# A change to a kernel

A Trainium2 kernel in raw Bass. Each change is traced through the code before it is run; then its result is given, and at the end why.

## The inputs

From the reference program:

~~~python
D_MODEL = 1024
BATCH = 1
SEQ = 512
DEPTH = 1
MLSTM_HEADS = 4
MLSTM_HEAD_DIM = D_MODEL // MLSTM_HEADS
MLSTM_WIDTH = MLSTM_HEADS * MLSTM_HEAD_DIM
MLSTM_CONV = 4
MLSTM_CHUNK = 128
ATTN_GROUPS = ((128, 1), (512, 4), (2048, 16))
ATTN_HEADS_PER_GROUP = 8
ATTN_HEAD_DIM = 64
ATTN_N_GROUPS = len(ATTN_GROUPS)
ATTN_HEADS = ATTN_N_GROUPS * ATTN_HEADS_PER_GROUP
ATTN_WIDTH = ATTN_HEADS * ATTN_HEAD_DIM
ATTN_OUT = ATTN_HEADS_PER_GROUP * ATTN_HEAD_DIM
ATTN_BLOCK = 128
N_BUCKETS = 32
MAX_DISTANCE = 2048
D_FF = -(-8 * D_MODEL // (3 * 256)) * 256
EPS = 1e-6
IN_SIZES = (MLSTM_WIDTH, MLSTM_WIDTH, MLSTM_WIDTH, 2 * MLSTM_HEADS, MLSTM_WIDTH,
            ATTN_WIDTH, ATTN_WIDTH, ATTN_WIDTH, 2 * D_MODEL)
IN_WIDTH = sum(IN_SIZES)
GLA_HEADS = 4
GLA_DK = 128
GLA_DV = 256
GLA_GATE_RANK = 16
GLA_TAU = 16.0
GLA_CHUNK = 64
NSA_HEADS = 8
NSA_GROUPS = 2
NSA_REP = NSA_HEADS // NSA_GROUPS
NSA_DH = 64
NSA_CMP_LEN = 32
NSA_CMP_STRIDE = 16
NSA_SLC_LEN = 64
def setup_inputs(seed=0):
    out = dict(first_inputs(seed))
    for name, value in second_inputs(seed + 1).items():
        if name != "x":
            out[name + "_2"] = value
    return out
def setup_inputs(seed=0):
    import zlib
    import numpy as np
    out = dict(_drawn_inputs(seed))
    spreads = {}
    factors = {'conv_b': 5.586, 'mlstm_norm_g': 4.632, 'nsa_cmp_pe_k_2': 29.98, 'norm_ffn_g': 3.435}
    for name, (base, spread) in spreads.items():
        noise = np.random.default_rng([zlib.crc32(name.encode()), seed]).standard_normal(out[name].shape)
        drawn = base * np.exp(spread * noise) if base else spread * noise
        out[name] = jnp.asarray(drawn.astype(out[name].dtype))
    for name, factor in factors.items():
        out[name] = (out[name] * factor).astype(out[name].dtype)
    return out
~~~

## The kernel

This version passes the check below. Parts that the changes do not touch are left out, as marked.

~~~python
import itertools
import numpy as np
import concourse.bass as bass
from concourse import mybir
from contextlib import ExitStack
D = 1024
S = 512
DFF = 2816
NR = 3
NW = 3
FFN_PARTS = [(0, 8), (8, 16), (16, 22)]
LAST_K = 16
# ... lines 13 to 23 left out
for _name, _n in [("mix_g", 8), ("conv_w", 64), ("conv_b", 16), ("mnorm", 8), ("ffn_g", 8), ("final_g", 8),
                  ("pre2", 8), ("post2", 8), ("fpre2", 8), ("fpost2", 8), ("balpha", 4), ("glag", 2),
# ... lines 26 to 43 left out
def unit_order():
    u = []
    def add(name, j, k0=0, k=8):
# ... lines 47 to 72 left out
    def head(h, between):
# ... lines 74 to 76 left out
        for i, (n, j) in enumerate(own):
# ... lines 78 to 121 left out
AT = {(n, j, k0): i for i, (n, j, k0, nk) in enumerate(UNITS)}
# ... lines 123 to 141 left out
    slot, before, holder, h = {}, {}, [None] * (2 * NW), 0
# ... lines 143 to 157 left out
        for key, at, reader in chunks:
# ... lines 159 to 165 left out
def place_raw():
    order, user, slot, before = list(range(NR)), {}, {}, {}
    for i, (name, j, k0, nk) in enumerate(UNITS):
# ... lines 169 to 184 left out
    def next(self, *name):
        self.n += self.by
        self.named(*name)
        return self.sem, self.by
# ... lines 189 to 193 left out
    def wait_ge(self, sem, value):
        if sem is not None and self.passed.get(id(sem), 0) < value:
            self.passed[id(sem)] = value
            self.eng.wait_ge(sem, value)
# ... lines 198 to 200 left out
class Order:
    def __init__(self):
        self.ring, self.taken, self.turn = [0, 1, 2, 3], 0, 0
        self.holder, self.bank, self.before, self.later = {}, {}, {}, []
        self.turns_apart, self.gates_held, self.fresh, self.steps = False, True, None, []
    def hold(self, bank, *key):
        self.bank[key], self.before[key] = bank, self.holder.get(bank)
# ... lines 208 to 232 left out
    x_tokens = o_tokens = tok_products = tok_square = tok_gain = tok_root = tok_final = tok_out = none
# ... lines 234 to 243 left out
                    quarter(e, it, self.q)
                    if self.q == 3:
                        evict(e, it)
                    self.q += 1
                    return
            elif it[0] == "decay":
                e.decay(it[1], 0)
                e.later.append(("decay", it[1], 1))
            self.work.pop(0)
            self.q = 0
    def quarters(self, n):
        for _ in range(n):
            self.step()
            self.done += 1
    def __call__(self, w=1):
        self.acc += w * self.total / self.points
        while self.done < int(self.acc + 1e-6):
            self.step()
            self.done += 1
    def drain(self, last=False):
        while self.work:
            self.step()
        if last:
            flush_all(self.e)
def settle(e):
    if e.fresh is not None:
        e.activate(e.fresh)
    e.fresh = None
def decays_on(e):
    while e.steps:
        e.decay_exp(*e.steps.pop(0))
def flush(e, turns=True):
    settle(e)
    now = sorted(e.later, key=lambda x: x[0] != "unit")
    e.later = []
    for what, i, part in now:
        if what == "unit":
            name = UNITS[i][0]
            if name in TOKENS and part == turned_in(name):
                if not turns or (name == "small2" and e.gates_held):
                    e.later.append((what, i, part))
                    continue
                e.turn_bank("tokens", i)
            e.after(i, part)
            if part < PARTS.get(name, 1):
                e.later.append(("unit", i, part + 1))
        elif what == "decay":
            e.decay(i, part)
            e.steps.append((i, part))
            if part < 1:
                e.later.append(("decay_on", i, part + 1))
        elif what == "decay_on":
            e.later.append(("decay", i, part))
        elif what == "log_sigmoids_on":
            e.later.append(("log_sigmoids", i, part))
        elif what == "log_sigmoids":
            e.log_sigmoids_end(i)
            if i == 0:
                e.decay(0, 0)
                e.steps.append((0, 0))
                e.later.append(("decay", 0, 1))
            if i < 3:
                e.later.append(("log_sigmoids_on" if i else "log_sigmoids", i + 1, 1))
        elif what == "yg" and part:
            e.later.append(("yg", i, part - 1))
        elif what == "yg":
            e.split_yg(i)
        elif what == "final":
            e.final_norm(i)
            if i < 7:
                e.later.append(("final", i + 1, 1))
def flush_all(e):
    while e.later:
        flush(e)
def post_parts(name, j):
    if name == "post2" and j == 0:
        return ((0, 0, 256), (1, 256, 512))
    return ((0, 0, 512),)
def ahead(e, i):
    if i + 2 < len(UNITS):
        e.split(i + 2)
    settle(e)
    decays_on(e)
    if i + 5 < len(UNITS):
        e.load(i + 5)
def quarter(e, i, q):
    if q == 0:
        ahead(e, i)
        e.sum_bank("sum", i)
    e.products(i, range(2 * q, 2 * q + 2))
    if q % 2:
        flush(e, not e.turns_apart)
def evict(e, i):
    e.evict(i)
    if UNITS[i][0] == "gr":
        e.fresh = i
    if UNITS[i][0] in PARTS or UNITS[i][:1] + UNITS[i][2:3] == ("down", 16):
        e.later.append(("unit", i, 1))
def unit(e, i):
    nk = UNITS[i][3]
    ahead(e, i)
    e.sum_bank("sum", i)
    if nk == 6:
        e.products(i, range(6))
    else:
        e.products(i, range(nk // 2))
        flush(e, not e.turns_apart)
        e.products(i, range(nk // 2, nk))
    flush(e, not e.turns_apart)
    evict(e, i)
def lead(e, a, norm, last=True):
    b, c = a + 1, a + 2
    if norm == "n3":
        return lead_two(e, a)
    for q in range(4):
        if q == 0:
            ahead(e, a)
            e.sum_bank("sum", a)
        if q == 3:
            e.turn_bank("mean", norm)
            e.mean(norm)
        e.products(a, range(2 * q, 2 * q + 2))
        if q % 2:
            flush(e)
        if q == 0:
            e.sum_bank("sum", b)
        e.products(b, range(2 * q, 2 * q + 2))
        if q % 2:
            flush(e)
    ahead(e, b)
    quarter(e, c, 0)
    quarter(e, c, 1)
    e.norm_root(norm)
    evict(e, a)
    flush_all(e)
    evict(e, b)
    quarter(e, c, 2)
    quarter(e, c, 3)
    if last:
        evict(e, c)
def lead_post(e, a):
    b, c, d = a + 1, a + 2, a + 3
    for i in (a, b, c):
        e.sum_bank("sum", i)
    for k in range(4):
        for i in (a, b, c):
            e.hi_products(i, k)
        for i in (a, b, c):
            e.lo_products(i, k)
    for k in (4, 5):
        for i in (a, b, c):
# ... lines 395 to 434 left out
    for norm in ("n3", "n4"):
# ... lines 436 to 530 left out
    at = 9
# ... lines 532 to 572 left out
def attention_blocks(e):
    items = [(hp, b) for hp in range(4) for b in range(4)]
    at, e.turns_apart = unit_of("qa", 1), True
    for m, (hp, b) in enumerate(items):
# ... lines 577 to 647 left out
    at = unit_of("gate" + sfx)
# ... lines 649 to 670 left out
def ffn_pairs(e, sfx, at):
# ... lines 672 to 674 left out
    for n, (kind, i, x) in enumerate(steps):
# ... lines 676 to 683 left out
    for n, (kind, i, x) in enumerate(steps):
# ... lines 685 to 738 left out
def last(e):
# ... lines 740 to 747 left out
    for d in (0, 1):
        e.sum_bank("tok", d)
# ... lines 750 to 773 left out
    for d in (0, 1):
        e.tok_final(d)
# ... lines 776 to 778 left out
    at = unit_of("small2")
# ... lines 780 to 851 left out
def nsa(e):
    e.enter_nsa()
    at = unit_of("mg")
# ... lines 855 to 887 left out
    for m, it in enumerate(items):
# ... lines 889 to 953 left out
def program(e):
# ... lines 955 to 961 left out
    post(e, "post2")
# ... lines 963 to 965 left out
def build(nc, xT_d, wst_d, con_d, col_d, relb_d, oh_d, wa2_d, w1_d, w2_d, out_d, scr_d, mx_d):
# ... lines 967 to 972 left out
    with ExitStack() as ctx:
# ... lines 974 to 978 left out
        HL = sb("HL", [128, 8, 512], r32)
        AH = sb("AH", [128, 8, 512], r32)
        AL = sb("AL", [128, 8, 512], r32)
# ... lines 982 to 988 left out
        PS = ctx.enter_context(nc.psum_tensor("PS", [128, 8, 512], f32))
        RB = sb("RB", [128, 512])[:, :]
        VT = sb("VT", [128, 512])
        GT = sb("GT", [128, 96])
# ... lines 993 to 999 left out
        def at(*name):
            return reached[name] if counted else reached.get(name, (None, 0))
        counted = False
        unit_sum = signal("unit_sum")
# ... lines 1004 to 1010 left out
        dve_done = {n: signal("dve_" + n) for n in ("norm", "mlstm", "attn", "ffn", "gla", "nsa")}
# ... lines 1012 to 1019 left out
        out_done = [signal(f"out_done{i}", 16) for i in range(2)]
        gain_in, gates_in, small_in = signal("gain_in", 16), signal("gates_in", 16), signal("small_in", 16)
        V = A = T = G = S = Mute()
# ... lines 1023 to 1140 left out
        SUMS = {"n1": parts(13836, *[512] * 8), "n2": [SS0[:, 0:512], SS0[:, 512:1024], SS1[:, 0:512]],
                "n3": parts(0, 512, 512, 512), "n4": parts(1536, 512, 512, 512), "post2": parts(0, 512, 512, 512),
                "last": [plain("HH", n, LAST_S) for n in range(4)]}
        TMP = {"post2": parts(nsa_at + 8192, 512, 512, 512, 512)}
        SRC = {"post2": NM3}
        ON_DVE = {"post2": (0, 1)}
        LT = [plain("HL", n, LAST_S) for n in range(4)] + [plain("HH", n, LAST_S) for n in range(4, 8)]
        OG, SQT = [plain("HL", 4 + d) for d in (0, 1)], [plain("HL", 6 + d) for d in (0, 1)]
        XTK, GB = [plain("AL", 6 + d) for d in (0, 1)], [plain("AH", 6 + d) for d in (0, 1)]
        TS = GT[:, 0:8]
# ... lines 1151 to 1193 left out
        def two_sums(norm):
            return (0, 7) if norm == "post2" else (0,)
# ... lines 1196 to 1204 left out
                return kd, heads_of(kdt[j % 2])
            if name == "gv":
                return vtm, heads_of(gv[j // 2 % 2])[:, :, j % 2 * 128:j % 2 * 128 + 128]
            return vtm, heads_of({"vs": NVS, "vw": NVW}[name])
        class Sync(Order):
            def start(s):
                for g, (j, n) in enumerate(((0, 1), (1, 1), (2, 2), (4, 2), (6, 2))):
                    d = S.dma_start(XT[:, j:j + n, :], xT_d[:, j:j + n, :])
                    d.then_inc(*x_in[g].next("x", g))
                    if g < 2:
                        s.load(g)
                    if g == 1:
                        S.dma_start(WG, wst_d[2, :, 0:292]).then_inc(*gates_in.next("gates"))
                s.load(3)
                S.dma_start(tab[0:32, :], relb_d).then_inc(*table_in.next("tab"))
                S.dma_start(oh[0:33, :], oh_d).then_inc(*table_in.next("oh"))
                s.load(4)
                n = CON["big"]
                S.dma_start(C[:, n:NCON], con_d[:, n:NCON]).then_inc(*con_rest_in.next("con_rest"))
            def load(s, i):
                name, j, k0, nk = UNITS[i]
                if name == "small2":
                    sp.wait_ge(*at("prod", unit_of("up", 20), 6))
                    S.dma_start(WS, wst_d[i, :, 0:624]).then_inc(*small_in.next("small"))
                    return
                for key in R_BEFORE[i]:
                    sp.wait_ge(*at(*key))
                d = S.dma_start(raw(i)[:, 0:nk * 128], wst_d[i, :, 0:nk * 128])
                d.then_inc(*raw_in[R_SLOT[i]].next("raw", i))
            def store_vectors(s):
                sp.wait_ge(*at("free", "vector", 2))
                d = S.dma_start(scr_d.rearrange("g h i -> h g i"), vecs[0:24, :].rearrange("p (g i) -> p g i", g=3))
                d.then_inc(*vector_out.next("vectors"))
            def load_max(s, hs):
                sp.wait_ge(*at("max_out"))
                for h in hs:
                    if h == 2:
                        sp.wait_ge(*at("gate_m"))
                    elif h == 3:
                        sp.wait_ge(*at("columns_turned"))
                    row = bass.AP(mx_d.tensor, mx_d.offset + 512 * h, [[0, 128], [1, 512]])
                    S.dma_start(MX[h], row).then_inc(*max_in[h].next("max", h))
            def enter_attention(s):
                sp.wait_ge(*at("vectors"))
                sp.wait_ge(*at("summed", 3, 3))
            def load_bias(s, hp):
                if hp > 1:
                    sp.wait_ge(*at("free", "qk", hp - 2, 3, 0))
                for i in (0, 1):
                    for g, a, n in ((2, 0, 128), (1, 128, 128), (0, 256, 256)):
                        src = bass.AP(scr_d.tensor, scr_d.offset + (g * 32 + 2 * hp + i) * 384, [[1, 128], [1, n]])
                        d = S.dma_start(BI[hp % 2][:, 512 * i + a:512 * i + a + n], src)
                        d.then_inc(*bias_in[hp % 2].next("bias", hp, i, g))
            def attention_softmax(s, hp, b):
                if b == 3 and hp < 2:
                    s.load_bias(hp + 2)
            def enter_gla(s):
                sp.wait_ge(*at("free", "sum", unit_of("down", 0, 16)))
                for g in LS_ROWS[:3]:
                    S.dma_start(wa2[g:g + 16, :], wa2_d).then_inc(*wa2_in.next("wa2", g))
                S.dma_start(w2s, w2_d).then_inc(*w2_in.next("w2"))
            def compress_load(s):
                sp.wait_ge(*at("across", 3, 1))
                for c in (0, 1):
                    S.dma_start(W1[c], w1_d[c]).then_inc(*w1_in.next("w1", c))
            def enter_last(s):
                sp.wait_ge(*at("unit", unit_of("down2", 7, 0)))
                for d in (0, 1):
                    S.dma_start(GB[d], wst_d[len(UNITS), :, 512 * d:512 * d + 512]).then_inc(*gain_in.next("gain", d))
            def last_out(s, p):
                sp.wait_ge(*at("x", "last", 2 * p))
                sp.wait_ge(*at("x", "last", 2 * p + 1))
# ... lines 1277 to 1288 stand in the diff
                for n in range(WARM_START):
                    T.matmul(PS[:, 7, 0:256], VT[:, 0:128], VT[:, 0:256], start=True, stop=True)
            def keep_warm(s, n):
                pe.wait_ge(*at("free", *s.holder[4]))
                for _ in range(n):
                    T.matmul(PS[:, 4, 0:256], ident(), con("ba", 0, 256), start=True, stop=True)
            def free(s, *key):
                if s.before[key]:
                    pe.wait_ge(*at("free", *s.before[key]))
            def products(s, i, ks):
                name, j, k0, nk = UNITS[i]
                XH, XL, x = moving(name, k0)
                out = PS[:, s.bank["sum", i], :]
                for k in ks:
                    wh, wl = weight(WH, i, k), weight(WL, i, k)
                    if k == 0:
                        s.free("sum", i)
                        pe.wait_ge(*at("lo", i))
                    pe.wait_ge(*at(x, "lo", k))
                    T.matmul(out, wh, XH[:, k, :], start=k == 0, stop=False)
                    T.matmul(out, wh, XL[:, k, :], start=False, stop=False)
                    m = T.matmul(out, wl, XH[:, k, :], start=False, stop=k == nk - 1)
                    if k == nk - 1:
                        m.then_inc(*unit_sum.next("unit", i))
            def gates_products(s, r):
                b = s.bank["gates",]
                pe.wait_ge(*at("gates", "scaled"))
                for k in range(4 * r, 4 * r + 4):
                    pe.wait_ge(*at("x", (0, 1, 2, 2, 3, 3, 4, 4)[k]))
                    o = k % 4 * 32
                    t = T.matmul(PS[o:o + 32, b, :], WG[:, 32 * k:32 * k + 32], XT[:, k, :], start=r == 0, stop=r == 1)
                if r:
                    t.then_inc(*pe_done["mlstm"].next("gates", "sum"))
            def small_products(s, r):
                b = s.bank["small",]
                if r == 0:
                    s.free("small")
                    pe.wait_ge(*at("small", "scaled"))
                for k in (2 * r, 2 * r + 1):
                    pe.wait_ge(*at("free", "sum", unit_of("down", k, 16)))
                    o = k % 2 * 64
                    t = T.matmul(PS[o:o + 64, b, :], WS[:, 64 * k:64 * k + 64], XT[:, k, :], start=r == 0, stop=r == 3)
                if r == 3:
                    t.then_inc(*pe_done["gla"].next("small", "sum"))
            def small_select(s, i):
                s.free("sum", i)
                pe.wait_ge(*at("free", "small"))
                t = T.matmul(PS[0:112, s.bank["sum", i], :], WS[:, 512:624], small_sums, start=True, stop=True)
                t.then_inc(*unit_sum.next("unit", i))
            def gates_select(s):
                s.free("sum", 2)
                pe.wait_ge(*at("free", "gates"))
                t = T.matmul(PS[0:36, s.bank["sum", 2], :], WG[:, 256:292], gate_sums, start=True, stop=True)
                t.then_inc(*unit_sum.next("unit", 2))
            def hi_products(s, i, k):
                name, j, k0, nk = UNITS[i]
                XH, XL, x = moving(name, k0)
                out = PS[:, s.bank["sum", i], :]
                if k == 0:
                    s.free("sum", i)
                    pe.wait_ge(*at("lo", i))
                pe.wait_ge(*at(x, "hi", k))
                T.matmul(out, weight(WH, i, k), XH[:, k, :], start=k == 0, stop=False)
                T.matmul(out, weight(WL, i, k), XH[:, k, :], start=False, stop=False)
            def lo_products(s, i, k):
                name, j, k0, nk = UNITS[i]
                XH, XL, x = moving(name, k0)
                pe.wait_ge(*at(x, "lo", k))
                T.matmul(PS[:, s.bank["sum", i], :], weight(WH, i, k), XL[:, k, :], start=False, stop=False)
            def pair_products(s, sfx, i, c):
                key, o = {0: (("sum_z", i), 0), 1: (("sum", i), 0), 2: (("sum", i + 1), 256), 3: (("sum", i + 1), 0),
                          4: (("sum_z", i), 256), 5: (("sum", i), 256), 6: (("sum_w", i), 0)}[c]
                out = PS[:, s.bank[key], o:o + 256]
# ... lines 1362 to 1376 left out
            def fold(s, norm):
# ... lines 1378 to 1380 left out
                for n in two_sums(norm):
                    pe.wait_ge(*(at("sq", norm, 7, 0) if n else at("acc", norm, 6 if len(two_sums(norm)) > 1 else 7)))
                    src = sums(norm, n)
                    for q in range(4):
                        if n == 7 and q == 2:
                            pe.wait_ge(*at("sq", norm, 7))
# ... lines 1387 to 1389 left out
            def mean(s, norm):
# ... lines 1391 to 1393 left out
                for n in ns:
                    pe.wait_ge(*(at("sq", norm, 7) if n else at("acc", norm, 6 if len(ns) > 1 else 7)))
# ... lines 1396 to 1425 left out
            def o_tokens(s, d):
                b = s.bank["tok", d]
                s.free("tok", d)
# ... lines 1429 to 1432 left out
            def tok_products(s, d, ks):
                out = PS[:, s.bank["tok", d], :]
                for k in ks:
# ... lines 1436 to 1440 left out
                    if k == 5:
                        m.then_inc(*unit_sum.next("tok", d))
# ... lines 1443 to 1649 left out
            def nsa_scores(s, it):
# ... lines 1651 to 1657 left out
                for m, br in enumerate(branches):
                    for x, (q, k) in enumerate(((QNH[i % 2], KNH[br]), (QNH[i % 2], KNL[br]), (QNL[i], KNH[br]))):
# ... lines 1660 to 1691 left out
            def nsa_out(s, it, last):
# ... lines 1693 to 1697 left out
                for m, br in enumerate(branches):
# ... lines 1699 to 1713 left out
        class Scalar(Order):
# ... lines 1715 to 1739 left out
            def square(s, norm, n, src, scale=1.0):
# ... lines 1741 to 1743 left out
                t.then_inc(*act_done["norm"].next("sq", norm, n))
# ... lines 1745 to 1808 left out
            def evict(s, i):
# ... lines 1810 to 1831 left out
                elif name == "out2":
                    act.wait_ge(*at("unit", i))
                    if j < 7:
                        s.square("post2", j, PS[:, s.bank["sum", i], :])
# ... lines 1836 to 1838 left out
                    act.wait_ge(*at("acc", "post2", 5))
                    for h in (0, 1):
                        t = A.activation(sums("post2", j)[:, 256 * h:256 * h + 256],
                                         PS[:, s.bank["sum", i], 256 * h:256 * h + 256], ACT.Square)
                        t.then_inc(*act_done["norm"].next(*(("sq", "post2", j) if h else ("sq", "post2", j, 0))))
# ... lines 1844 to 1984 left out
                    for m in range(len(branches)):
                        P = NS[x][:, 512 * hd + m * W:512 * hd + (m + 1) * W]
                        t = A.activation(P, P, ACT.Exp, bias=NST[x][:, 0, hd, m:m + 1], accum_out=NST[x][:, 1, hd, m:m + 1])
                    t.then_inc(*act_done["nsa"].next("p", it, hd))
            def few_scores(s, it):
                i = it[0]
                act.wait_ge(*at("free", "sum", unit_of("nq", i)))
                if i > 1:
                    act.wait_ge(*at("scored", (i - 2, *NSA_PARTS[-1])))
                A.activation(QNH[i % 2], NQ[i], ACT.Copy, scale=1.0).then_inc(*act_done["nsa"].next("q_hi", i))
            def few_exp(s, it):
                act.wait_ge(*at("below", it))
                A.activation(Sc, Sc, ACT.Exp).then_inc(*act_done["nsa"].next("p", it))
            def nsa_turn(s, it, hd):
                n = len(it[2]) * (it[1] + 1) * 128
                if hd == 0:
                    act.wait_ge(*at("p_turned", it, hd))
                    t = A.activation(NPT[:, 0:n], PS[:, s.bank["nturn", it, hd], 0:n], ACT.Copy, scale=1.0)
                    t.then_inc(*act_done["nsa"].next("free", "nturn", it, hd))
            def few_turn(s, it, hd):
                act.wait_ge(*at("p_turned", it, hd))
                t = A.activation(NPC[0:31, 512 * hd:512 * hd + 512], PS[0:31, s.bank["nturn", it, hd], :], ACT.Copy,
                                 scale=1.0)
                t.then_inc(*act_done["nsa"].next("free", "nturn", it, hd))
            def keep_yn(s, i):
                act.wait_ge(*at("pv", i))
                t = A.activation(NQ[i], PS[:, s.bank["npv", i], :], ACT.Copy, scale=1.0)
                t.then_inc(*act_done["nsa"].next("free", "npv", i))
            def split_yn(s, j):
                act.wait_ge(*at("free", "npv", j))
                act.wait_ge(*at("unit", unit_of("pg", 7)))
                t = A.activation(HH[:, j, :], NQ[j], ACT.Copy, scale=1.0)
                t.then_inc(*act_done["nsa"].next("yn", "hi", j))
            def post_factor(s, name):
                act.wait_ge(*at("folded", name))
                t = A.activation(RC[:, 4:8], PS[:, s.bank["fold", name], 0:4], ACT.Sqrt, bias=col("eps"))
                t.then_inc(*act_done["norm"].next("free", "fold", name))
            def enter_last(s):
                A.activation(RC[:, 15:16], RC[:, 12:13], ACT.Sqrt)
            def last_fold(s):
                act.wait_ge(*at("folded", "last"))
                t = A.activation(RC[:, 4:7], PS[:, s.bank["last_fold",], 0:3], ACT.Sqrt, bias=col("eps"))
                t.then_inc(*act_done["norm"].next("free", "last_fold"))
            def tok_root(s):
                act.wait_ge(*at("tok_bias"))
                act.wait_ge(*at("sq", "tok", 1))
                t = A.activation(TS[:, 3:4], TS[:, 1:2], ACT.Sqrt, bias=TS[:, 2:3], scale=1.0 / D)
                t.then_inc(*act_done["norm"].next("tok_sqrt"))
            def post_next(s, name, j):
                if name == "post2":
                    if j in ON_DVE[name]:
                        for x, a, b in post_parts(name, j):
                            act.wait_ge(*at("x", name, j, x))
                            t = A.activation(HH[:, j, a:b], XT[:, j, a:b], ACT.Copy, scale=col("fpre2", j))
                            t.then_inc(*act_done["norm"].next("h4", "hi", j, x))
                        act_done["norm"].named("h4", "hi", j)
                    else:
                        act.wait_ge(*at("x", name, j))
                        s.scaled_hi("h4", HH, j, XT[:, j, :], col("fpre2", j))
                    t = A.activation(SN3[:, j, :], XT[:, j, :], ACT.Square, scale=1.0)
                    t.then_inc(*act_done["norm"].next("sq", "n5", j))
            def last_evict(s, j):
                act.wait_ge(*at("free", "last", j))
                if j > 3:
                    act.wait_ge(*at("acc", "last", j - 3))
                t = A.activation(last_square(j), OT2[:, j, 0:LAST_S], ACT.Square)
                t.then_inc(*act_done["norm"].next("sq", "last", j))
            def x_tokens(s, d):
                act.wait_ge(*at("x_tok", d))
                t = A.activation(XTK[d], PS[:, s.bank["x_tok", d], :], ACT.Copy, scale=1.0)
                t.then_inc(*act_done["norm"].next("free", "x_tok", d))
            def tok_square(s, d):
                act.wait_ge(*at("tok", d))
# ... lines 2058 to 2066 stand in the diff
                V.memset(VT[:, :], 0.0).then_inc(*dve_done["norm"].next("warm_tile"))
                dve.wait_ge(*at("col"))
                V.tensor_tensor(GG, COL[:, COLS["final_g"]:COLS["final_g"] + 8], GG, ALU.mult).then_inc(
                    *dve_done["norm"].next("gg"))
                for j in range(8):
                    dve.wait_ge(*at("x", (0, 1, 2, 2, 3, 3, 4, 4)[j]))
                    s.scaled_lo("h1", HH, HL, j, XT[:, j, :], col("mix_g", j))
                    if j < 2:
                        s.split(j)
                    elif j % 2:
                        for n in (j - 2, j - 1) if j < 7 else (5, 6, 7):
                            dve.wait_ge(*at("sq", "n1", n))
                            if n > 1:
                                dve.wait_ge(*at("acc", "n1", n - 1))
                            t = V.tensor_tensor(sums("n1", 0), sums("n1", 0), sums("n1", n), ALU.add)
                            t.then_inc(*dve_done["norm"].next("acc", "n1", n))
                V.memset(xc[:, 0:4], 0.0).then_inc(*dve_done["mlstm"].next("conv_start"))
            def scaled_lo(s, x, XH, XL, j, src, g):
                dve.wait_ge(*at(x, "hi", j))
                t = V.scalar_tensor_tensor(out=XL[:, j, :], in0=src, scalar=g, in1=f(XH[:, j, :]), op0=ALU.mult,
                                           op1=ALU.subtract)
                t.then_inc(*dve_done["norm"].next(x, "lo", j))
            def rest_of(s, x, XH, XL, j, src):
                dve.wait_ge(*at(x, "hi", j))
                t = V.tensor_tensor(XL[:, j, :], src, f(XH[:, j, :]), ALU.subtract)
                t.then_inc(*dve_done["norm"].next(x, "lo", j))
            def split(s, i):
                n = UNITS[i][3] * 128
                if lo_on_pool(i):
                    return
                if UNITS[i][0] == "small2":
                    dve.wait_ge(*at("small"))
                    w = WS[:, 0:512].rearrange("p (k c) -> p k c", k=8)
                    t = V.tensor_tensor(w, w, wide(GG, 64), ALU.mult)
                    t.then_inc(*dve_done["gla"].next("small", "scaled"))
                    return
                dve.wait_ge(*at("raw", i))
                dve.wait_ge(*at("hi", i))
                t = V.tensor_tensor(whole(WL, i, n), raw(i)[:, 0:n], f(whole(WH, i, n)), ALU.subtract)
                t.then_inc(*weight_lo.next("lo", i))
            def chunk_add(s, i, c):
                if c in (None, 0, 1, 3):
                    return
                r1, r2 = raw(i), raw(i + 1)
                if c == 2:
                    dve.wait_ge(*at("raw", i + 1))
                    t = V.tensor_tensor(r2[:, 0:512], r2[:, 0:512], r2[:, 512:1024], ALU.add)
                elif c == 4:
                    dve.wait_ge(*at("added", i, 2))
                    dve.wait_ge(*at("lo", i, 0))
                    t = V.tensor_tensor(r1[:, 0:512], r1[:, 0:512], r2[:, 0:512], ALU.subtract)
                elif c == 5:
                    dve.wait_ge(*at("added", i, 4))
                    dve.wait_ge(*at("lo", i, 1))
                    t = V.tensor_tensor(r1[:, 512:1024], r1[:, 512:1024], r1[:, 0:512], ALU.add)
                else:
                    dve.wait_ge(*at("added", i, 4))
                    dve.wait_ge(*at("lo", i, 3))
                    t = V.tensor_tensor(r2[:, 512:1024], r2[:, 512:1024], r1[:, 0:512], ALU.add)
                t.then_inc(*dve_done["ffn"].next("added", i, c))
            def chunk_lo(s, i, c):
                if c is None:
                    return s.split(i)
                if c in LO_ON_POOL:
                    return
                dve.wait_ge(*at("hi", i, c))
                t = V.tensor_tensor(chunk(WL, i, c), raw_chunk(i, c), f(chunk(WH, i, c)), ALU.subtract)
                t.then_inc(*weight_lo.next("lo", i, c))
            def forms_x(s, sfx, m):
                g = "fpre2" if sfx else "ffn_g"
                dve.wait_ge(*at("free", "spread", "n5" if sfx else "n2"))
                if m:
                    dve.wait_ge(*at("forms", "lo", sfx, m - 1, 0))
# ... lines 2140 to 2211 left out
            def post_sum(s, ns):
                for n in ns:
                    dve.wait_ge(*at("sq", "n5", n))
# ... lines 2215 to 2227 left out
            def evict(s, i):
# ... lines 2229 to 2319 left out
                elif name == "out2":
                    dve.wait_ge(*at("sq", "post2", j))
# ... lines 2322 to 2674 left out
            def nsa_scale(s, it):
# ... lines 2676 to 2682 left out
                for hd in (0, 1):
                    for m, br in enumerate(branches):
# ... lines 2685 to 2698 left out
                V.tensor_tensor(S3, S3, wide(few_max, 31), ALU.subtract).then_inc(
                    *dve_done["nsa"].next("below", it))
                i = it[0]
                dve.wait_ge(*at("q_hi", i))
                V.tensor_tensor(QNL[i], NQ[i], f(QNH[i % 2]), ALU.subtract).then_inc(
                    *dve_done["nsa"].next("q_lo", i))
            def few_scale(s, it):
                S3, g = Sc.rearrange("p (m k) -> p m k", m=8), GT[:, 3 * it[0]:3 * it[0] + 1]
                m01 = con("m01")
                dve.wait_ge(*at("p", it))
                V.tensor_reduce(few_sum, S3, AX, ALU.add).then_inc(*dve_done["nsa"].next("sum", it))
                dve.wait_ge(*at("sum", it))
                V.reciprocal(few_sum, few_sum).then_inc(*dve_done["nsa"].next("inverse", it))
                dve.wait_ge(*at("inverse", it))
                dve.wait_ge(*at("free", "tokens", unit_of("small2")))
                V.tensor_tensor(few_sum.rearrange("p (d n) -> p d n", d=2), few_sum.rearrange("p (d n) -> p d n", d=2),
                                bass.AP(g.tensor, g.offset, [list(g.ap[0]), [12, 2], [24, 4]]), ALU.mult).then_inc(
                    *dve_done["nsa"].next("few_share", it))
                V.tensor_tensor(Sc.rearrange("p (d k) -> p d k", d=2), Sc.rearrange("p (d k) -> p d k", d=2),
                                bass.AP(m01.tensor, m01.offset, [list(m01.ap[0]), [0, 2], [1, 124]]), ALU.mult).then_inc(
                    *dve_done["nsa"].next("few_masked", it))
                dve.wait_ge(*at("few_masked", it))
                V.tensor_tensor(S3, S3, wide(few_sum, 31), ALU.mult).then_inc(
                    *dve_done["nsa"].next("p_scaled", it))
            def nsa_turn(s, it, hd):
                n = len(it[2]) * (it[1] + 1) * 128
                if hd == 1:
                    dve.wait_ge(*at("p_turned", it, hd))
                    t = V.tensor_copy(NPT[:, 512:512 + n], PS[:, s.bank["nturn", it, hd], 0:n])
                    t.then_inc(*dve_done["nsa"].next("free", "nturn", it, hd))
            def rest_yn(s, j):
                s.rest_of("yn", HH, HL, j, NQ[j])
            def post_norm(s, name, j):
                dve.wait_ge(*at("factor", name))
                if j > 3:
                    dve.wait_ge(*at("x", name, j - 4))
                for x, a, b in post_parts(name, j):
                    t = V.scalar_tensor_tensor(out=TMP[name][j % 4][:, a:b], in0=SRC[name][:, j, a:b],
                                               scalar=col(name, j), in1=PS[:, s.bank["factor", name], a:b],
                                               op0=ALU.mult, op1=ALU.mult)
                    t.then_inc(*dve_done["norm"].next("post", name, j, x))
                dve_done["norm"].named("post", name, j)
                if j == 7:
                    dve_done["norm"].named("free", "factor", name)
            def post_next(s, name, j):
                if name == "post2":
                    dve.wait_ge(*at("x", name, j))
                    s.scaled_lo("h4", HH, HL, j, XT[:, j, :], col("fpre2", j))
            def last_evict(s, j):
                dve.wait_ge(*at("last", j))
                dve.wait_ge(*at("free", "sum", unit_of("down2", j, 8)))
                x = OT2[:, j, 0:LAST_S]
                t = V.tensor_tensor(x, x, PS[:, s.bank["last", j], 0:LAST_S], ALU.add)
                t.then_inc(*bank_read.next("free", "last", j))
            def last_fold(s):
                dve.wait_ge(*at("sq", "last", 7))
                dve.wait_ge(*at("acc", "last", 6))
                acc = last_square(0)
                t = V.tensor_tensor(acc, acc, last_square(7), ALU.add)
                t.then_inc(*dve_done["norm"].next("acc", "last", 7))
                dve.wait_ge(*at("free", "last_fold"))
                V.reciprocal(RC[:, 0:3], RC[:, 4:7]).then_inc(*dve_done["norm"].next("root", "last"))
            def last_norm(s, j):
                dve.wait_ge(*at("last_factor"))
                dve.wait_ge(*at("free", "last", j))
                t = V.scalar_tensor_tensor(out=LT[j], in0=OT2[:, j, 0:LAST_S], scalar=col("fpost2", j),
                                           in1=PS[:, s.bank["last_factor",], 0:LAST_S], op0=ALU.mult, op1=ALU.mult)
                t.then_inc(*dve_done["norm"].next("post", "last", j))
            def last_add(s, j):
                if j > 5:
                    x = XT[:, j, 0:LAST_S]
                    dve.wait_ge(*at("post", "last", j))
# ... lines 2771 to 2777 stand in the diff
                if d == 0:
                    t = V.tensor_scalar(TS[:, 2:3], TS[:, 0:1], 1.0 / D, EPS, ALU.mult, ALU.add)
                    t.then_inc(*dve_done["norm"].next("tok_bias"))
            def tok_root(s):
                dve.wait_ge(*at("tok_sqrt"))
                V.reciprocal(TS[:, 4:5], TS[:, 3:4]).then_inc(*dve_done["norm"].next("root", "tok"))
            def tok_final(s, d):
# ... lines 2785 to 2795 stand in the diff
                        dve.wait_ge(*at("post", name, j, x))
                        V.tensor_tensor(XT[:, j, a:b], XT[:, j, a:b], TMP[name][j % 4][:, a:b], ALU.add).then_inc(
                            *dve_done["norm"].next("x", name, j, x))
                    dve_done["norm"].named("x", name, j)
        class Pool(Order):
            def start(s):
                G.memset(r3, 1.0).then_inc(*pool_done["mlstm"].next("gate_one"))
                pool.wait_ge(*at("col"))
                pool.wait_ge(*at("gates"))
                w = WG[:, 0:256].rearrange("p (k c) -> p k c", k=8)
                t = G.tensor_tensor(w, w, wide(col("mix_g", 0, n=8), 32), ALU.mult)
                t.then_inc(*pool_done["mlstm"].next("gates", "scaled"))
            def add_up(s, norm, n):
                if n in two_sums(norm):
                    return
                acc = sums(norm, 0)
                pool.wait_ge(*at("sq", norm, n))
                if n > 1:
                    pool.wait_ge(*at("acc", norm, n - 1))
                t = G.tensor_tensor(acc, acc, sums(norm, n), ALU.add)
                t.then_inc(*pool_done["norm"].next("acc", norm, n))
            def split(s, i):
                n = UNITS[i][3] * 128
                if not lo_on_pool(i):
                    return
                pool.wait_ge(*at("raw", i))
                pool.wait_ge(*at("hi", i))
                t = G.tensor_tensor(whole(WL, i, n), raw(i)[:, 0:n], f(whole(WH, i, n)), ALU.subtract)
                t.then_inc(*weight_lo_pool.next("lo", i))
            def chunk_lo(s, i, c):
                if c is None:
                    return s.split(i)
                if c not in LO_ON_POOL:
                    return
                pool.wait_ge(*at("hi", i, c))
                t = G.tensor_tensor(chunk(WL, i, c), raw_chunk(i, c), f(chunk(WH, i, c)), ALU.subtract)
                t.then_inc(*weight_lo_pool.next("lo", i, c))
            def forms_lo(s, sfx, m):
                a = 1792 * m
                pool.wait_ge(*at("forms", "hi", sfx, m))
                t = G.tensor_tensor(TL[sfx][:, a + 1024:a + 1792], TF[:, 1024:1792],
                                    f(TH[sfx][:, a + 1024:a + 1792]), ALU.subtract)
                t.then_inc(*pool_done["ffn"].next("forms", "lo", sfx, m, 1))
            def after(s, i, p):
                name, j, k0, nk = UNITS[i]
                if name == "down":
                    s.add_up("n3", j)
                    s.add_up("n4", j)
            def evict(s, i):
                name, j, k0, nk = UNITS[i]
                if name in ("out", "out2"):
                    s.add_up({"out": "n2", "out2": "post2"}[name], j)
                elif name in ("gate", "gate2"):
                    pool.wait_ge(*at("free", "spread", norm_of(name)))
                    pool.wait_ge(*at("silu", i))
                    t = G.tensor_tensor(ffn_tile(name, j, 1), ffn_tile(name, j, 0), RB, ALU.mult)
                    t.then_inc(*pool_done["ffn"].next("silu2", i))
                elif name == "gk":
                    pool.wait_ge(*at("free", "sum", i))
                    pool.wait_ge(*at("decay_kd", j))
                    pool.wait_ge(*at(*(("free", "tokens", unit_of("gk", j - 1)) if j else ("turned", unit_of("small2")))))
                    G.tensor_tensor(kd, kx, EKD[j % 2], ALU.mult).then_inc(*pool_done["gla"].next("kd", j))
            def rms(s, dst, src, scale, done, *name):
                G.tensor_scalar(dst, src, scale, EPS, ALU.mult, ALU.add).then_inc(*done.next(*name, "mean"))
                pool.wait_ge(*at(*name, "mean"))
                G.tensor_tensor(dst, dst, col("nhalf", 0, n=dst.shape[1]), ALU.pow).then_inc(*done.next(*name))
            def numerators(s, h):
                pool.wait_ge(*at("aggr", h))
                s.rms(rs_m, var, 1.0, pool_done["mlstm"], "rs_m", h)
            def gla_outs(s, h):
                pool.wait_ge(*at("squared", h))
                s.rms(gst[:, 8:12], gst[:, 0:4], 1.0 / 256, pool_done["gla"], "rs_g", h)
            def last_evict(s, j):
                if 0 < j < 7:
                    pool.wait_ge(*at("sq", "last", j))
# ... lines 2871 to 2873 left out
                    G.tensor_tensor(acc, acc, last_square(j), ALU.add).then_inc(*pool_done["norm"].next("acc", "last", j))
# ... lines 2875 to 2885 left out
        sp = pe = act = dve = pool = Waits(Mute())
        for engine in (Sync, Tensor, Scalar, Vector, Pool):
# ... lines 2888 to 2891 left out
        V, A, T, G, S = nc.vector, nc.scalar, nc.tensor, nc.gpsimd, nc.sync
        sp, act, pool, dve, pe = Waits(S), Waits(A), Waits(G), Waits(V), Waits(T)
# ... lines 2894 to 2909 left out
def constant_tables():
# ... lines 2911 to 2928 left out
    for g, (win, dil, step) in enumerate(((128, 1, 1), (512, 4, 4), (2048, 16, 4))):
# ... lines 2930 to 2965 left out
def pack_units(inputs):
# ... lines 2967 to 2969 left out
    m = {n: w_in[:, pts[i]:pts[i + 1]] for i, n in enumerate(names)}
    pts = np.cumsum([0, 512, 512, 1024, 1024, 16, 512, 128, 128, 128, 128, 128, 128, 24, 1024, 1024])
    names = ["gq", "gk", "gv", "gr", "al", "nq_", "kc", "vc", "ks", "vs", "kw", "vw", "gt", "mg", "mn"]
    m.update({n: w_in2[:, pts[i]:pts[i + 1]] for i, n in enumerate(names)})
# ... lines 2974 to 2983 left out
    for i, (name, j, k0, nk) in enumerate(order):
# ... lines 2985 to 2996 left out
def pack_cols(inputs):
# ... lines 2998 to 3009 left out
    put("post2", inputs["norm_mix_post_2"][0])
# ... lines 3011 to 3025 left out
def kernel(**inputs):
# ... lines 3027 to 3041 left out
    for i, k in enumerate(("nsa_cmp_w2_k_2", "nsa_cmp_w2_v_2")):
# ... lines 3043 to 3060 left out
~~~

## The check

Each version is built for the chip and then run in the instruction-level simulator with its race detector on. The run must end, and the outputs must be finite and agree with the reference within bounds. A version can fail by a data race, a semaphore race, a deadlock, NaN or inf, wrong values, a read of memory that it has not written, or a refusal by the build. The simulator fills memory that was never written with NaN and refuses most reads of bytes that still belong to an earlier tile.

## Change 1, to the kernel above

~~~diff
--- before.py
+++ after.py
@@ -1277,12 +1277,12 @@
                 o = out_d[:, 2 * LAST_S * p:2 * LAST_S * (p + 1)].rearrange("p (j t) -> p j t", j=2)
                 S.dma_start(o, XT[:, 2 * p:2 * p + 2, 0:LAST_S]).then_inc(*out_done[0].next("out", p))
             def tok_out(s, d):
-                o = 3072 + 512 * d
-                sp.wait_ge(*at("tok_final", d, 0))
-                S.dma_start(out_d[:, o:o + 256], OG[d][:, 0:256]).then_inc(*out_done[0].next("out", "tok", d, 0))
+                if d == 0:
+                    sp.wait_ge(*at("tok_final", d))
+                    S.dma_start(out_d[:, 3072:3584], OG[d]).then_inc(*out_done[0].next("out", "tok", d))
             def finish(s):
-                sp.wait_ge(*at("out", "tok", 1, 0))
-                sp.wait_ge(*at("out", "tok", 1, 1))
+                sp.wait_ge(*at("out", "tok", 0))
+                sp.wait_ge(*at("out", "tok", 1))
         class Tensor(Order):
             def start(s):
                 pe.wait_ge(*at("warm_tile"))
@@ -2058,9 +2058,9 @@
                 t = A.activation(SQT[d], PS[:, s.bank["tok", d], :], ACT.Square, accum_out=TS[:, d:d + 1])
                 t.then_inc(*act_done["norm"].next("sq", "tok", d))
             def tok_out(s, d):
-                o = 3072 + 512 * d + 256
-                act.wait_ge(*at("tok_final", d, 1))
-                A.dma_start(out_d[:, o:o + 256], OG[d][:, 256:512]).then_inc(*out_done[1].next("out", "tok", d, 1))
+                if d == 1:
+                    act.wait_ge(*at("tok_final", d))
+                    A.dma_start(out_d[:, 3584:4096], OG[d]).then_inc(*out_done[1].next("out", "tok", d))
         class Vector(Order):
             def start(s):
                 V.memset(RC[:, 12:13], 0.0).then_inc(*dve_done["norm"].next("awake"))
@@ -2771,7 +2771,7 @@
                     t = V.tensor_tensor(x, x, LT[j], ALU.add)
                     t.then_inc(*dve_done["norm"].next("x", "last", j))
             def tok_gain(s, d):
-                dve.wait_ge(*at("sq", "tok", d))
+                dve.wait_ge(*(at("tok", d) if d else at("sq", "tok", d)))
                 dve.wait_ge(*at("gain", 1))
                 t = V.tensor_tensor(OG[d], PS[:, s.bank["tok", d], :], GB[d], ALU.mult)
                 t.then_inc(*dve_done["norm"].next("tok_gain", d))
@@ -2785,11 +2785,9 @@
                 dve.wait_ge(*at("root", "tok"))
                 dve.wait_ge(*at("free", "x_tok", d))
                 dve.wait_ge(*at("tok_gain", d))
-                for x, a in enumerate((0, 256)):
-                    o = OG[d][:, a:a + 256]
-                    t = V.scalar_tensor_tensor(out=o, in0=o, scalar=TS[:, 4:5], in1=XTK[d][:, a:a + 256],
-                                               op0=ALU.mult, op1=ALU.add)
-                    t.then_inc(*dve_done["norm"].next("tok_final", d, x))
+                t = V.scalar_tensor_tensor(out=OG[d], in0=OG[d], scalar=TS[:, 4:5], in1=XTK[d], op0=ALU.mult,
+                                           op1=ALU.add)
+                t.then_inc(*dve_done["norm"].next("tok_final", d))
             def post_add(s, name, j):
                 if j in ON_DVE[name]:
                     for x, a, b in post_parts(name, j):
~~~

### Trace

1. The hunks, in order.
 - Sync `tok_out`: one DMA of `OG[0]` to `out_d[:, 3072:3584]` on `out_done[0]`, only for d = 0. It replaces a 256-column half for each d.
 - Sync `finish`: waits on ("out","tok",0) and ("out","tok",1) instead of (1,0) and (1,1).
 - Scalar `tok_out`: one DMA of `OG[1]` to `out_d[:, 3584:4096]` on `out_done[1]`, only for d = 1.
 - Vector `tok_gain`: for d = 1 the wait becomes ("tok",1) instead of ("sq","tok",1). It touches PSUM bank `s.bank["tok", 1]` and `OG[1]`.
 - Vector `tok_final`: one 512-column instruction per d and one name ("tok_final", d), in place of two halves.

2. Output coverage. Before, d = 0 covered 3072:3328 and 3328:3584, and d = 1 covered 3584:3840 and 3840:4096. After, 3072:3584 and 3584:4096. The same 1024 columns are written once each, and `OG[d]` is 512 wide, since `tok_gain` writes it from the 512-column `PS[:, s.bank["tok", d], :]`. Shapes match on both DMAs.

3. Names and counts. Is any old name still waited for? ("tok_final", d, x) was read only by the two `tok_out` methods in the printed lines, and both now ask for ("tok_final", d), which `t.then_inc(*dve_done["norm"].next("tok_final", d))` sets. Two increments on `dve_done["norm"]` disappear, but values come from `next`, which recounts in the first pass over the engines, so later values are not fixed constants. `finish` asks for ("out","tok",0), set by Sync, and ("out","tok",1), set by Scalar. Both are issued exactly once for d = 0 and 1. No wait is left without a producer.

4. Shared DMA semaphore. `out_done[0]` also carries the `last_out` DMAs. Can the wait in `finish` be met early by a mixture of completions? The Trainium skill, on why a DMA increments by 16, warns that an intermediate total of two DMAs in flight tells nothing about either. The token DMA waits for the final norm and, if it is the last issued on that semaphore, its value is the full sum, reached only when every DMA on it has landed. The order of the calls is in left-out lines of `last(e)`. `out_done[1]` gets the d = 1 DMA, and its only printed wait is in `finish`. Nothing printed breaks here.

5. `tok_final`. The instruction is `out=OG[d], in0=OG[d], scalar=TS[:, 4:5], in1=XTK[d]`. Writers: `OG[d]` from `tok_gain`, waited by ("tok_gain", d). `TS[:, 4:5]` from `tok_root`, waited by ("root","tok"). `XTK[d]` from ACT's `x_tokens`, waited by ("free","x_tok", d). Two SBUF tensors and a [P, 1] fp32 scalar are legal on VectorE. In and out coincide exactly, element for element. The two DMA reads wait for the whole instruction. This hunk closes.

6. `tok_gain`, d = 0. Wait ("sq","tok",0), then the multiply into `OG[0]`. Then `TS[:, 2:3]` is made from `TS[:, 0:1]`, the accumulator of `A.activation(SQT[d], ..., accum_out=TS[:, d:d + 1])` for d = 0. The old wait is kept for d = 0, so that read is ordered.

7. `tok_gain`, d = 1, data dependences. Does something of ("sq","tok",1) still feed this instruction? The branch `if d == 0` is not taken, so no TS column is read. `TS[:, 1:2]` is read by ACT's `tok_root`, which itself has `act.wait_ge(*at("sq", "tok", 1))`. `GB[1]` is covered by ("gain",1). Bank contents are complete at ("tok",1), set by `m.then_inc(*unit_sum.next("tok", d))`, the same name ACT uses in `act.wait_ge(*at("tok", d))`. `OG[1]` is `HL` 5 and `SQT[1]` is `HL` 7, so the two destinations do not overlap. Values are therefore right by data flow alone.

8. `tok_gain`, d = 1, the bank itself. Which engines touch `s.bank["tok", 1]` after ("tok",1)? ACT: `A.activation(SQT[d], PS[:, s.bank["tok", d], :], ACT.Square, ...)`. DVE: `V.tensor_tensor(OG[d], PS[:, s.bank["tok", d], :], GB[d], ALU.mult)`. Both read all 128 partitions and all 512 columns of one 2 KiB bank, hence every quadrant. Before, DVE waited for ACT's completion increment. Now both wait only for the matmul.

9. Is there another edge? DVE's previous instructions wait for ("sq","tok",0), which proves only that ACT finished square 0. The next ACT token instruction can be square 1. DVE then runs `tok_gain` 0 and `tok_bias`, and reaches `tok_gain` 1 with nothing that names square 1. `tok_gain` 1 also waits ("gain",1), a DMA from SP behind `enter_last`, which says nothing about ACT. In the other direction ACT's square 1 waits for no `tok_gain`. ("tok_bias") comes only in ACT's `tok_root`, which also waits for square 1. No printed edge orders the two reads.

10. Can they really overlap? Square 1 over 512 columns costs about 186 ns + 427 ns, plus whatever its accumulator and write-back add. DVE's `tok_gain` 0 over 512 columns with a PSUM source costs about (120 + 512)/0.96, near 660 ns, and `tok_bias` follows. If bank 1 is complete before square 0 ends, the two reads are close and may miss each other. If ("tok",1) comes later, as it may when d = 1 is multiplied second, both engines are released by the same increment and read together.

11. Does read against read matter? The Trainium skill's PSUM page says it does: ScalarE reading and VectorE reading one bank and quadrant raise `PSUM_COLLISION` on every execute, and the colliding readers mostly get wrong data. Its rule is to guard by bank and quadrant, not by address. The evict of "out2" keeps to that, with `dve.wait_ge(*at("sq", "post2", j))` after ACT's square of the same sum bank. A plain data-race rule, which needs a write, would not cover this pair; a bank-conflict rule does.

12. Deadlock. Sync and ACT each wait for their own ("tok_final", d). DVE issues both finals after ("root","tok"), which needs ACT's `tok_sqrt` and `sq` 1. ACT's DMA lies behind those. The new wait only loosens DVE. No cycle appears.

13. Weighing. The output split and naming close. The one fault is the loss of the edge from ACT's Square of bank ("tok",1) to DVE's multiply from the same bank, an unordered two-engine access to one PSUM bank. The doubt is whether the check reports two reads. The forecast is a PSUM bank conflict in the race detector.

Verdict before the run: it fails with a data race (chance of passing: 32 in 100).

### Result

The version failed with a data race.

~~~text
PsumBankConflict: PSUM bank conflict (core 0): Activation READ(PS) and the earlier DVE READ(PS) both use PSUM bank 5, partitions 0-31, and nothing orders them: the earlier instruction is DVE instruction #1893 and engine Activation is only synchronized with DVE instructions through #1880.
Prior Instruction I-7692 : DVE TensorTensor wait:S[unit_sum]>=462 out=[dt.float32@HLplain5_76_set:[[512, 128], [1, 512]]] in=[dt.float32@PS_set+2560:[[4096, 128], [1, 512]], dt.float32@AHplain7_82_set:[[512, 128], [1, 512]]] op=AluOpType.mult  update:S[dve_norm]++1
Current Instruction I-3244 : ACT Activation wait:S[unit_sum]>=462 out=[dt.float32@HLplain7_78_set:[[512, 128], [1, 512]], dt.float32@GT_set+1:[[96, 128], [1, 1]]] in=[dt.float32@PS_set+2560:[[4096, 128], [1, 512]], 0, 1, 0] func=ActivationFunctionType.Square  update:S[act_norm]++1
~~~

## Trying a fix

Steps 8 and 9 found this. Bank 5 is `s.bank["tok", 1]`: DVE #1893 is `tok_gain` 1, ACT I-3244 is square 1, and both carry only `unit_sum` >= 462. A repair must order the two reads; the former wait on ("sq","tok",1) does so.

~~~diff
--- before.py
+++ after.py
@@ -2772,5 +2772,5 @@
                     t.then_inc(*dve_done["norm"].next("x", "last", j))
             def tok_gain(s, d):
-                dve.wait_ge(*(at("tok", d) if d else at("sq", "tok", d)))
+                dve.wait_ge(*at("sq", "tok", d))
                 dve.wait_ge(*at("gain", 1))
                 t = V.tensor_tensor(OG[d], PS[:, s.bank["tok", d], :], GB[d], ALU.mult)
~~~

DVE reads bank 5 only after square 1 has completed, and that completion already implies the matmuls, so the pair is ordered. ACT's square 1 waits for no `tok_gain`, so no cycle arises; this wait stood in the passing kernel. The whole-width `tok_final` and the two 512-column output DMAs stay. The remaining risk is a fault hidden behind this one, such as the wait in `finish` on `out_done[0]`, whose call order is left out. Chance of passing: 93 in 100.

The patched version passed the check.

The run confirms that the restored wait in `tok_gain` orders the two reads, and that the merged `tok_final` and both 512-column DMAs pass with it; no chip run was made. It cures the fault and gives up one part of the change: `tok_gain` 1 starting at ("tok", 1). Making ACT's square 1 wait for ("tok_gain", 1) would likely order them too, untested. The order of the DMAs on `out_done[0]`, on which the wait in `finish` depends, stands in left-out lines.

## Why change 1 failed

Two engines may not use one PSUM bank and quadrant at once, reads against reads included; the Trainium skill's PSUM page gives this rule, and the check enforces it as an order. Before the change, the wait for ("sq", "tok", d) protected these lines for both d. By that page a read-read overlap on a chip raises `PSUM_COLLISION` and mostly returns wrong data. Whether these two reads would overlap in time was not run.

The trace in hindsight. Steps 8, 9 and 11 hold and decided it. Step 10's timing was an estimate and was not needed, since the checker asks for an order, not an overlap. The result settles step 13's doubt whether two reads are reported: they are. Step 4 left the order of the DMAs on `out_done[0]` to left-out lines; the patched version keeps the changed `tok_out` and `finish`, and the check accepts them.

To carry over. When a wait on another engine's completed read of a PSUM bank is relaxed to a wait on the matmul, check whether both engines then read the same quadrant of that bank unordered; sharing no written bytes is not enough.
